# A change to a kernel

A Trainium2 kernel in Tile for eight cores. Each change is traced through the code before it is run; then its result is given, and at the end why.

## The inputs

From the reference program:

~~~python
D_MODEL = 1024
BATCH = 1
SEQ = 1024
DEPTH = 1
GRID_W = 64
CTX_LEN = 256
NA_HEADS = 8
NA_DH = 64
NA_W = NA_HEADS * NA_DH
NA_KH = 8
NA_KW = 16
GDN_HEADS = 4
GDN_DK = 128
GDN_DV = 128
GDN_W = GDN_HEADS * GDN_DV
GDN_QKV_W = 2 * GDN_HEADS * GDN_DK + GDN_W
GDN_CHUNK = 64
CONV_K = 5
ROPE_AXIS_DIM = GDN_DK // 2
ROPE_BASE = 10000.0
EPS = 1e-6
MIX_W = NA_W + GDN_W
IN_WIDTHS = (NA_W, NA_W, NA_W, NA_W, GDN_QKV_W, GDN_W, 2 * GDN_HEADS, 2 * GDN_HEADS)
IN_DIM = sum(IN_WIDTHS)
IN_SPLITS = tuple(int(s) for s in np.cumsum(IN_WIDTHS)[:-1])
kernel_name = 'hybrid_natten_gdn_diffusion_block'
_drawn_inputs = setup_float32
def setup_float32(seed: int = 0) -> dict:
    key = jax.random.key(0)
    ks = jax.random.split(key, 16)
    f32 = jnp.float32
    nrm = lambda kk, shape, s: jax.random.normal(kk, shape, f32) * s
    x = nrm(ks[0], (BATCH, SEQ, D_MODEL), 1.0)
    c = nrm(ks[1], (BATCH, D_MODEL), 1.0)
    ctx = nrm(ks[2], (BATCH, CTX_LEN, D_MODEL), 1.0)
    c_ctx = nrm(ks[3], (D_MODEL,), 1.0)
    w_ada = nrm(ks[4], (DEPTH, D_MODEL, 3 * D_MODEL), 0.5 * D_MODEL ** -0.5)
    b_ada = nrm(ks[5], (DEPTH, 3 * D_MODEL), 0.01)
    g_pre = 1.0 + nrm(ks[6], (DEPTH, D_MODEL), 0.02)
    g_post = 1.0 + nrm(ks[7], (DEPTH, D_MODEL), 0.02)
    w_in = nrm(ks[8], (DEPTH, D_MODEL, IN_DIM), D_MODEL ** -0.5)
    conv_w = nrm(ks[9], (DEPTH, CONV_K, GDN_QKV_W), CONV_K ** -0.5)
    rpb = nrm(ks[10], (DEPTH, NA_HEADS, 2 * NA_KH - 1, 2 * NA_KW - 1), 0.1)
    A_log = jnp.log(jax.random.uniform(ks[11], (DEPTH, 2, GDN_HEADS), f32, 1.0, 16.0))
    dt = jnp.exp(jax.random.uniform(ks[12], (DEPTH, 2, GDN_HEADS), f32,
                                    math.log(1e-3), math.log(1e-1)))
    dt_bias = dt + jnp.log(-jnp.expm1(-dt))
    gdn_norm_w = 1.0 + nrm(ks[13], (DEPTH, GDN_DV), 0.02)
    w_out = nrm(ks[14], (DEPTH, MIX_W, D_MODEL), MIX_W ** -0.5)
    return {'x': x, 'c': c, 'ctx': ctx, 'c_ctx': c_ctx, 'w_ada': w_ada, 'b_ada': b_ada,
            'g_pre': g_pre, 'g_post': g_post, 'w_in': w_in, 'conv_w': conv_w, 'rpb': rpb,
            'A_log': A_log, 'dt_bias': dt_bias, 'gdn_norm_w': gdn_norm_w, 'w_out': w_out}
def setup_float32(seed=0):
    import zlib
    import numpy as np
    out = dict(_drawn_inputs(seed))
    spreads = {}
    factors = {'b_ada': 4.821, 'g_pre': 6.551, 'g_post': 8.0, 'rpb': 8.0, 'gdn_norm_w': 8.0}
    for name, (base, spread) in spreads.items():
        noise = np.random.default_rng([zlib.crc32(name.encode()), seed]).standard_normal(out[name].shape)
        drawn = base * np.exp(spread * noise) if base else spread * noise
        out[name] = jnp.asarray(drawn.astype(out[name].dtype))
    for name, factor in factors.items():
        out[name] = (out[name] * factor).astype(out[name].dtype)
    return out
def setup_inputs():
    return {k: jnp.asarray(v).astype(jnp.bfloat16) for k, v in setup_float32(0).items()}
~~~

## The kernel

This version passes the check below. Parts that the changes do not touch are left out, as marked.

~~~python
import numpy as np
import ml_dtypes
from concourse import mybir
import concourse.bass as bass
from concourse.libnrt import get_dma_mask_from_physical, logical_to_physical_core_id
from concourse.kernels.custom_comms.mesh import (
    tile_mesh_allgather_device,
    tile_mesh_alltoall_device,
)
AF = mybir.ActivationFunctionType
ALU = mybir.AluOpType
AX = mybir.AxisListType
BF = mybir.dt.bfloat16
HF = mybir.dt.float16
F32 = mybir.dt.float32
NEG = -1.0e30
G8 = [list(range(8))]
KSET = [(0, 4), (0, 4), (0, 5), (1, 6), (2, 7), (3, 8), (4, 8), (4, 8)]
LEVELS = [1, 2, 4, 8, 16, 32, 64]
def input_shard_spec():
    a8 = ("core_a", "core_b", "hbm")
    return {"w_ada": (None, None, a8), "x": (None, a8, None), "ctx": (None, a8, None)}
def _bf(a):
    return np.ascontiguousarray(np.asarray(a, np.float32).astype(ml_dtypes.bfloat16))
def _hf(a):
    return np.ascontiguousarray(np.asarray(a, np.float32).astype(np.float16))
def _mkap(ap, dims):
    from concourse.ap import AP
    return AP(tensor=ap.tensor, offset=ap.offset, ap=dims)
def _peers(arm):
    base = arm.logical - arm.logical % 8
    def to(r):
        ph = logical_to_physical_core_id(base + r, arm.node_id_4)
        return ph % 8, get_dma_mask_from_physical(int(arm) % 128, ph)
    return arm.logical % 8, to
def _tables():
    t = {}
    eye = np.eye(128, dtype=np.float32)
    rev = eye[::-1].copy()
    dirc = np.zeros((2, 128, 2), np.float32)
    dirc[0, :, 1] = 1
    dirc[1, :, 0] = 1
    permt = np.stack([eye, rev])
    t["dirf"] = np.concatenate([permt, dirc], 2)
    t["perm"] = _hf(permt)
    tok = np.arange(1024)
    inv = 10000.0 ** (-np.arange(0, 64, 2, dtype=np.float64) / 64)
    ar = (tok // 64)[:, None] * inv[None, :]
    ac = (tok % 64)[:, None] * inv[None, :]
    C = np.concatenate([np.cos(ar), np.cos(ar), np.cos(ac), np.cos(ac)], 1)
    S = np.concatenate([-np.sin(ar), np.sin(ar), -np.sin(ac), np.sin(ac)], 1)
    rope = np.zeros((2, 128, 2, 4, 128), np.float32)
    for d in range(2):
        for n, T in enumerate((C, S)):
            rope[d, :, n] = T[512 * d:512 * d + 512].reshape(4, 128, 128).transpose(1, 0, 2)
    t["rope"] = _hf(rope.reshape(2, 128, 1024))
    j = np.arange(128)
    tri = (j[:, None] <= j[None, :]).astype(np.float32)
    t["tri"] = tri
    t["cb"] = _bf(np.concatenate([eye, rev, np.where(j[None, :] >= j[:, None], 0.0, NEG)], 1))
    lm = np.zeros((128, 7, 64), np.float32)
    for l, b in enumerate(LEVELS):
        nb = np.arange(64) // b
        lm[:, l, :] = -1.0 * ((j[:, None] // b) == (2 * nb[None, :] + 1))
    t["ch"] = _hf(np.concatenate([eye, rev, lm.reshape(128, 448)], 1))
    deltas = [(-3, 0), (-2, 0), (-1, 0), (0, 0), (1, 0), (2, 0), (3, 0),
              (-2, 1), (-1, 1), (0, 1), (1, 1), (2, 1)]
    nm = np.zeros((128, 12, 128), np.float32)
    for bi, (dl, mk) in enumerate(deltas):
        qa, qc = j // 64, j % 64
        kb, kc = qa, qc
        cs = np.clip(qc - 8, 0, 48)
        ok = (kc[None, :] >= cs[:, None]) & (kc[None, :] < cs[:, None] + 16)
        if mk:
            dr = 2 * dl + kb[None, :] - qa[:, None]
            ok &= (dr >= -4) & (dr <= 3)
        nm[:, bi, :] = np.where(ok, 0.0, NEG)
    t["nmask"] = _bf(nm)
    return t
def kernel(tc, ins, outs):
    nc = tc.nc
    out = outs[0]
    T = _tables()
    D = {k: nc.inline_tensor(v, name="tb_" + k) for k, v in T.items()}
    sy = nc.sync
    pid = sy.partition_id()
    dr = sy.snap(pid % 2)
    hd = sy.snap(pid // 2)
    pid_v = nc.vector.partition_id()
    dr_v = nc.vector.snap(pid_v % 2)
    pid_a = nc.scalar.partition_id()
    dr_a = nc.scalar.snap(pid_a % 2)
    pid_p = nc.gpsimd.partition_id()
    pid_t = nc.tensor.partition_id()
    dr_t = nc.tensor.snap(pid_t % 2)
    bcol = nc.vector.snap(dr_v * 4 + pid_v // 2)
    from contextlib import ExitStack
    with ExitStack() as es:
        sb = es.enter_context(tc.sbuf_pool(name="sb", bufs=1))
        ps = es.enter_context(tc.psum_pool(name="ps", bufs=4))
        ps2 = es.enter_context(tc.psum_pool(name="ps2", bufs=2))
        dp = es.enter_context(tc.tile_pool(name="dp", bufs=1, space=bass.MemoryType.DRAM))
        tmp = es.enter_context(tc.sbuf_pool(name="tmp", bufs=1))
        def bank(dt=F32, name="b"):
            return ps.tile([128, 512 if dt == F32 else 1024], dt, name=name, tag="b")
        def t_(shape, dt=HF, name=None, tag=None):
            return sb.tile(shape, dt, name=name, tag=tag or name)
        aq = nc.scalar
        cb = t_([128, 384], BF, name="cb")
        aq.dma_start(out=cb[:], in_=D["cb"][:, :])
        identb, revb, negm = cb[:, 0:128], cb[:, 128:256], cb[:, 256:384]
        pv = t_([48, 128], BF, name="pv")
        aq.dma_start(out=pv[0:8, :], in_=ins["c"][0].rearrange("(k p) -> k p", p=128))
        aq.dma_start(out=pv[8:16, :], in_=ins["c_ctx"].rearrange("(k p) -> k p", p=128))
        wada = t_([128, 8, 384], BF, name="wada")
        sy.dma_start(out=wada[:], in_=ins["w_ada"][0].rearrange("(k p) n -> p k n", p=128))
        aq.dma_start(out=pv[16:40, :], in_=ins["b_ada"][0].rearrange("(k p) -> k p", p=128))
        aq.dma_start(out=pv[40:48, :], in_=ins["g_pre"][0].rearrange("(k p) -> k p", p=128))
        xt = t_([128, 1024], BF, name="xt")
        sy.dma_start(out=xt[:], in_=ins["x"][0])
        ct = t_([32, 1024], BF, name="ct")
        sy.dma_start(out=ct[:], in_=ins["ctx"][0])
        ch = t_([128, 704], name="ch")
        ident, rev = ch[:, 0:128], ch[:, 128:256]
        lmask = ch[:, 256:704].rearrange("p (l c) -> p l c", l=7)
        sy.dma_start(out=ch[:], in_=D["ch"][:, :])
        wv = ins["w_in"][0].rearrange("(k p) n -> p k n", p=128)
        wg = t_([128, 8, 3, 128], BF, name="wg")
        cwr = t_([15, 128], BF, name="cwr")
        gpr = t_([8, 128], BF, name="gpr")
        alog = t_([128, 2], BF, name="alog")
        def ldg(s):
            sy.dma_start(out=wg[:, :, s, :], in_=wv[:, :, bass.ds(hd * 128 + (2048 + 512 * s), 128)])
        sy.dma_start(out=alog[:, 0:1], in_=ins["A_log"][0].rearrange("d h -> (d h)")[bass.ds(dr * 4 + hd, 1)].partition_broadcast(128))
        sy.dma_start(out=alog[:, 1:2], in_=ins["dt_bias"][0].rearrange("d h -> (d h)")[bass.ds(dr * 4 + hd, 1)].partition_broadcast(128))
# ... lines 136 to 138 left out
        sy.dma_start(out=gpr[:], in_=ins["g_post"][0].rearrange("(k p) -> k p", p=128))
# ... lines 140 to 142 left out
        sy.dma_start(out=perm[:], in_=D["perm"][bass.ds(dr, 1)].rearrange("o p n -> (o p) n"))
        dirf = t_([128, 130], F32, name="dirf")
        sy.dma_start(out=dirf[:], in_=D["dirf"][bass.ds(dr, 1)].rearrange("o p n -> (o p) n"))
# ... lines 146 to 148 left out
        nhalf = t_([128, 16], F32, name="nhalf")
# ... lines 150 to 157 left out
        scr = dp.tile([1, 640], BF, name="scr")
        nc.gpsimd.dma_start(out=scr[:, :], in_=zpad[:])
        rawx = t_([128, 3, 516], name="rawx")
# ... lines 161 to 164 left out
        def pt_(shape, name, dt=F32):
            return sb.tile(shape, dt, name=name)
# ... lines 167 to 183 left out
        junk = tmp.tile([128, 1024], BF, name="junk", tag="junk", bufs=2)
        junk2 = tmp.tile([128, 1024], BF, name="junkb", tag="junk", bufs=2)
# ... lines 186 to 200 left out
        pX = ps2.tile([128, 1024], F32, name="pX", tag="na")
        pC = bank(F32, "pC")
        for k in range(8):
            nc.tensor.matmul(pX[:, k * 128:(k + 1) * 128], xt[:, k * 128:(k + 1) * 128], PdX[:], start=True, stop=True)
            nc.tensor.matmul(pC[:, k * 32:(k + 1) * 32], ct[:, k * 128:(k + 1) * 128], PdC[:], start=True, stop=True)
        madd = t_([128, 24, 2], F32, name="madd")
        nc.vector.tensor_tensor(out=madd[:], in0=mall[:].rearrange("p r (j v) -> p (r j) v", v=2),
                                in1=pvs[:, 16:40].unsqueeze(2).to_broadcast([128, 24, 2]), op=ALU.add)
        Gm = t_([128, 8, 2], F32, name="Gm")
        nc.vector.scalar_tensor_tensor(out=Gm[:], in0=madd[:, 8:16, :], scalar=1.0, in1=pvs[:, 40:48].unsqueeze(2).to_broadcast([128, 8, 2]),
                                       op0=ALU.add, op1=ALU.mult)
        hs = [t_([128, 4, 160], name=f"hs{h}") for h in range(2)]
        hT = [t_([128, 8, 4, 160], name=f"hT{h}") for h in range(2)]
        for k in range(8):
            for v, (src_, lo, hi) in enumerate(((pX[:, k * 128:(k + 1) * 128], 0, 128), (pC[:, k * 32:(k + 1) * 32], 128, 160))):
                if (k + v) % 2 == 0:
                    nc.scalar.activation(out=hs[k // 4][:, k % 4, lo:hi], in_=src_, func=AF.Identity,
                                         scale=Gm[:, k, v:v + 1], bias=madd[:, k, v:v + 1])
                else:
                    nc.vector.tensor_scalar(out=hs[k // 4][:, k % 4, lo:hi], in0=src_, scalar1=Gm[:, k, v:v + 1],
                                            scalar2=madd[:, k, v:v + 1], op0=ALU.mult, op1=ALU.add)
        with tc.collective(replica_groups=G8, sems=2, stream="hT", shared_outs=[hT[0][:], hT[1][:]]) as cc:
            incs = []
            for h in range(2):
                incs.append(cc.remote_dma_broadcast_einops(hT[h][:].rearrange("p r k c -> p r (k c)"), hs[h][:].rearrange("p k c -> p (k c)"),
                                                           remote_sem=cc.sems[h], repeat="R p f -> S p R f"))
            trig = cc.last_trigger
            for h in range(2):
                cc.wait_inc(cc.sems[h], incs[h], acquire=[hT[h][:]])
        wqk = t_([128, 8, 128], BF, name="wqk")
        wtm = t_([128, 8, 208], BF, name="wtm")
        ropet = t_([128, 1024], name="ropet")
        tri = t_([128, 128], F32, name="tri")
        nmask = t_([128, 12, 128], BF, name="nmask")
        gnw = t_([128, 128], BF, name="gnw")
        wout = t_([128, 8, 1024], BF, name="wout")
# ... lines 237 to 239 left out
        sy.dma_start(out=wtm[:, :, 0:64], in_=wv[:, :, bass.ds(pid * 64 + 1024, 64)])
        sy.dma_start(out=wtm[:, :, 64:128], in_=wv[:, :, bass.ds(pid * 64 + 1536, 64)])
        sy.dma_start(out=wtm[:, :, 128:192], in_=wv[:, :, bass.ds(pid * 64 + 3584, 64)])
        sy.dma_start(out=wtm[:, :, 192:208], in_=wv[:, :, 4096:4112])
        rope = ropet[:].rearrange("p (t a c) -> p t a c", t=2, a=4)
        sy.dma_start(out=ropet[:], in_=D["rope"][bass.ds(dr, 1)].rearrange("o p n -> (o p) n"))
        sy.dma_start(out=wqk[:, :, 0:64], in_=wv[:, :, bass.ds(pid * 64, 64)])
        sy.dma_start(out=wqk[:, :, 64:128], in_=wv[:, :, bass.ds(pid * 64 + 512, 64)])
        sy.dma_start(out=tri[:], in_=D["tri"][:, :])
        sy.dma_start(out=nmask[:], in_=D["nmask"][:, :, :])
        sy.dma_start(out=gnw[:], in_=ins["gdn_norm_w"][0].partition_broadcast(128))
        sy.dma_start(out=wout[:], in_=ins["w_out"][0].rearrange("(k p) n -> p k n", p=128))
        cwp = bank(F32, "cwp")
        nc.tensor.matmul(cwp[:, 0:15], cwr[:], identb[0:15, 0:15], start=True, stop=True)
        cw = t_([128, 15], F32, name="cw")
        nc.vector.tensor_copy(out=cw[:], in_=cwp[:, 0:15])
        wd = t_([128, 15, 128], name="wd")
        for a in (5, 6, 7, 8, 9, 0, 1, 2, 3, 4, 10, 11, 12, 13, 14):
            nc.vector.tensor_scalar(out=wd[:, a, :], in0=ident, scalar1=cw[:, a:a + 1], scalar2=None, op0=ALU.mult)
        al = pt_([128, 2], "al")
        nc.vector.tensor_copy(out=al[:], in_=alog[:])
        eA = pt_([128, 1], "eA")
        nc.scalar.activation(out=eA[:], in_=al[:, 0:1], func=AF.Exp)
        gpp = bank(BF, "gpp")
        nc.tensor.transpose(gpp[:, 0:8], gpr[:], identb[0:8, 0:8])
        ggc = pt_([128, 8], "ggc")
        nc.vector.tensor_tensor(out=ggc[:], in0=gpp[:, 0:8], in1=madd[:, 16:24, 0], op=ALU.mult)
        gdg = t_([128, 8, 128], name="gdg")
        for k in range(8):
            nc.vector.tensor_scalar(out=gdg[:, k, :], in0=ident[:], scalar1=ggc[:, k:k + 1], scalar2=None, op0=ALU.mult)
        grow = t_([128, 1024], F32, name="grow")
        for h in range(2):
# ... lines 272 to 283 left out
        DT = [t_([128, 5, 128], name=f"DT{g}") for g in range(2)]
# ... lines 285 to 291 left out
        O = t_([128, 3, 4, 128], name="O")
        R = t_([128, 3, 4, 128], name="R")
        C = t_([128, 3, 2, 128], name="C")
# ... lines 295 to 301 left out
        def QN(n, d):
            return chunk(0, n, d)
        ec = [0]
        def evac(out, in_):
            if ec[0] % 2 == 0:
                nc.scalar.copy(out=out, in_=in_)
            else:
                nc.vector.tensor_copy(out=out, in_=in_)
            ec[0] += 1
        def hx(k, lo, n):
            return hT[k // 4][:, lo:lo + n, k % 4, 0:128]
        def proj_x(s, dst):
            pj = bank(F32, "pj")
            for k in range(8):
                nc.tensor.matmul(pj[:].rearrange("p (a b) -> p a b", b=128), wg[:, k, s, :], hT[k // 4][:, bass.ds(dr_t * 4, 4), k % 4, 0:128], start=k == 0, stop=k == 7)
            evac(dst, pj[:])
        def proj_c(s, dst):
            pj = bank(F32, "pj")
            for k in range(8):
                nc.tensor.matmul(pj[:, 0:256], wg[:, k, s, :], hc[:, k, :], start=k == 0, stop=k == 7)
            evac(dst, pj[:, 0:256])
        def conv(s, ctx):
            pc = bank(F32, "pc")
            raw, dst, ln = (rawc, C, 2) if ctx else (rawx, O, 4)
            for a in range(ln):
                for tap in range(5):
                    nc.tensor.matmul(pc[:, a * 128:(a + 1) * 128], raw[:, s, a * 128 + tap:a * 128 + tap + 128], wd[:, s * 5 + tap, :], start=tap == 0, stop=tap == 4)
            nc.scalar.activation(out=dst[:, s], in_=pc[:, 0:ln * 128].rearrange("p (a b) -> p a b", b=128), func=AF.Silu)
        zs = t_([128, 8, 128], name="zs")
        ba = t_([128, 10, 16], F32, name="ba")
        def tokproj(n):
            pz = bank(F32, "pz")
            pzv = pz[:, 0:416].rearrange("p (a c) -> p a c", a=2)
            for a in range(2):
                for k in range(8):
                    h = hc[:, k, a * 128:(a + 1) * 128] if n < 2 else hT[k // 4][:, n + a - 2, k % 4, 0:128]
                    nc.tensor.matmul(pz[:, a * 208:(a + 1) * 208], h, wtm[:, k, :], start=k == 0, stop=k == 7)
            if n >= 2:
                nc.scalar.activation(out=zs[:, n - 2:n, :], in_=pzv[:, :, 64:192], func=AF.Silu)
            for a in range(2):
                t, last, o = (a, 1, 0) if n < 2 else (n + a - 2, 7, 2)
                nc.vector.tensor_copy(out=ba[:, bass.ds(dr_v * (last - 2 * t) + (t + o), 1), :], in_=pzv[:, a:a + 1, 192:208])
            nc.vector.tensor_copy(out=Vaug[:, n:n + 2, :], in_=pzv[:, :, 0:64])
        sk = t_([128, 3, 4], F32, name="sk")
        def sumsq(src, dst, n, mul):
            for a in range(n):
                jk = tmp.tile([128, 128], HF, name="jk", tag="jk", bufs=2)
# ... lines 349 to 354 left out
        def do_rope(xv):
            r1_ = tmp.tile([128, 4, 128], HF, name="r1_", tag="r1_", bufs=2)
            r2_ = tmp.tile([128, 4, 128], HF, name="r2_", tag="r2_", bufs=2)
# ... lines 358 to 366 left out
        def na_proj(g):
            n = 512 if g < 2 else 256
            pj = bank(F32, "pj")
            for k in range(8):
                if g < 2:
                    nc.tensor.matmul(pj[:].rearrange("p (a b) -> p a b", b=128), wqk[:, k, :], hx(k, 4 * g, 4), start=k == 0, stop=k == 7)
                else:
                    nc.tensor.matmul(pj[:, 0:256], wqk[:, k, :], hc[:, k, :], start=k == 0, stop=k == 7)
            if g < 2:
                nc.scalar.mul(out=qa[:, g * 512:g * 512 + n], in_=pj[0:64, 0:n], mul=0.125)
            nc.vector.tensor_copy(out=ka[:, g * 512:g * 512 + n], in_=pj[64:128, 0:n])
        for s in (1, 0, 2):
            proj_x(s, rawx[:, s, 2:514])
        ph = bank(F32, "ph")
        for s in range(3):
            for k in range(8):
                e = hT[k // 4][:, 3, k % 4, 126:128]
                e = _mkap(e, [list(e.ap[0]), [640 - 126, 2], [1, 2]])
                nc.tensor.matmul(ph[:, 4 * s:4 * s + 4].rearrange("p (a b) -> p a b", a=2), wg[:, k, s, :], e, start=k == 0, stop=k == 7)
        phv = ph[:, 0:12].rearrange("p (s t) -> p s t", t=4)
        nc.vector.tensor_scalar(out=rawx[:, :, 0:2], in0=phv[:, :, 0:2], scalar1=dirf[:, 128:129], scalar2=None, op0=ALU.mult)
        nc.vector.tensor_scalar(out=rawx[:, :, 514:516], in0=phv[:, :, 2:4], scalar1=dirf[:, 129:130], scalar2=None, op0=ALU.mult)
        hc = t_([128, 8, 256], name="hc")
        for h in range(2):
            nc.vector.tensor_copy(out=hc[:, 4 * h:4 * h + 4, :].rearrange("p k (s c) -> p s k c", c=32), in_=hT[h][:, :, :, 128:160])
        conv(1, False)
        conv(0, False)
        conv(2, False)
        proj_c(1, rawc[:, 1, 2:258])
        proj_c(2, rawc[:, 2, 2:258])
# ... lines 397 to 404 left out
        with tc.collective(replica_groups=G8, sems=1, stream="pair", shared_outs=[R[:]]) as cc:
            for arm in tc.SwitchCoreId([mybir.EngineType.Pool], n=512):
                r, to = _peers(arm)
                pp, mm = to(r ^ 1)
                cc.remote_dma(R[:], O[:], remote_sem=cc.sems[0], pid=pp, routing_id=arm.pa.rid, dma_engine_mask=mm)
                cc.wait_inc(cc.sems[0], bin(mm).count("1"), acquire=[R[:]])
        for n in range(0, 10, 2):
            tokproj(n)
# ... lines 413 to 420 left out
        nc.scalar.activation(out=beta[:], in_=gps[:, 0:10], func=AF.Tanh, scale=0.5)
        nc.vector.tensor_scalar(out=beta[:], in0=beta[:], scalar1=0.5, scalar2=0.5, op0=ALU.mult, op1=ALU.add)
        sp = pt_([128, 10], "sp")
        nc.scalar.activation(out=sp[:], in_=gps[:, 10:20], func=AF.Softplus, bias=al[:, 1:2])
        for g in range(3):
            na_proj(g)
        Xm = [t_([128, 7, 5, 128], name=f"Xm{g}", tag=f"hT{g}") for g in range(2)]
        for g in range(2):
            for l in range(7):
                nc.gpsimd.memset(Xm[g][:, l], 0.0)
        gg = pt_([128, 10], "gg")
        nc.vector.tensor_scalar(out=gg[:], in0=sp[:], scalar1=eA[:, 0:1], scalar2=-1.0, op0=ALU.mult, op1=ALU.mult)
        gp = bank(F32, "gp")
# ... lines 434 to 445 left out
        for lo, hi in ((0, 4), (4, 8), (8, 10)):
# ... lines 447 to 455 left out
        for (lo, hi, src0) in ((0, 4, 0), (4, 7, 4), (7, 11, 1), (11, 12, 5)):
# ... lines 457 to 464 left out
        for lo in range(0, 10, 2):
# ... lines 466 to 495 left out
        AQ = t_([128, 10, 2, 128], name="AQ")
        def mk_AQ(n):
            pk = bank(F32, "pkk")
            w = 2 if n >= 2 else 1
            nc.tensor.matmul(pk[:, 0:w * 128], kqT[:, n, 0, :], kqT[:, n, 0:w, :].rearrange("p a b -> p (a b)"), start=True, stop=True)
            nc.vector.scalar_tensor_tensor(out=AQ[:, n, 0:w, :], in0=pk[:, 0:w * 128].rearrange("p (a b) -> p a b", b=128), scalar=beta[:, n:n + 1],
                                           in1=dec[:, n:n + 1, :].to_broadcast([128, w, 128]), op0=ALU.mult, op1=ALU.mult)
        qkT = AQ[:, :, 1, :]
        a2i = t_([128, 8, 256], name="a2i")
        for i in range(8):
            nc.vector.tensor_copy(out=a2i[:, i:i + 1, 192:256], in_=zs[:, i:i + 1, 64:128])
        nm = pt_([128, 8], "nm")
        rcp = pt_([128, 8], "rcp")
        sums = pt_([128, 8], "sums")
        def na_geo(i):
            j0, j1 = KSET[i]
# ... lines 512 to 515 left out
        def na_S(i):
            j0, nk, b0, W = na_geo(i)
            pS = ps2.tile([128, 1024], F32, name="pSc", tag="na")
            qi = qa[:, i * 128:(i + 1) * 128]
            nc.tensor.matmul(pS[:, 0:512], identb, Bq[:, b0:b0 + 4, :].rearrange("p a b -> p (a b)"), start=True, stop=False)
            nc.tensor.matmul(pS[:, 0:512], qi, ka[:, j0 * 128:j0 * 128 + 512], start=False, stop=True)
            if nk == 5:
                nc.tensor.matmul(pS[:, 512:640], qi, ka[:, j0 * 128 + 512:j0 * 128 + 640], start=True, stop=False)
                nc.tensor.matmul(pS[:, 512:640], identb, Bq[:, b0 + 4, :], start=False, stop=True)
            nc.tensor.matmul(pS[:, nk * 128:W], qi, ka[:, 1024:1280], start=True, stop=True)
            nc.vector.tensor_reduce(out=nm[:, i:i + 1], in_=pS[:, 0:W], axis=AX.X, op=ALU.max, negate=True)
            P = tmp.tile([128, 896], HF, name="P", tag="P", bufs=2)
            nc.scalar.activation(out=P[:, 0:W], in_=pS[:, 0:W], func=AF.Exp, bias=nm[:, i:i + 1], accum_out=sums[:, i:i + 1])
            Ps[i] = P
        def na_T(i):
# ... lines 531 to 534 left out
            PT = tmp.tile([128, 896], HF, name="PT", tag="PT", bufs=2)
# ... lines 536 to 540 left out
        def na_O(i):
            j0, nk, b0, W = na_geo(i)
            PT = PTs[i]
            pO = bank(F32, "pO")
            vch = [j0 + a + 2 for a in range(nk)] + [0, 1]
            for a, vc in enumerate(vch):
                nc.tensor.matmul(pO[:, 0:64], PT[:, a * 128:(a + 1) * 128], Vaug[:, vc, :], start=a == 0, stop=a == nk + 1)
            nc.vector.reciprocal(out=rcp[:, i:i + 1], in_=sums[:, i:i + 1])
            nc.vector.scalar_tensor_tensor(out=a2i[:, i:i + 1, 0:64], in0=pO[:, 0:64].unsqueeze(1), scalar=rcp[:, i:i + 1], in1=zs[:, i:i + 1, 0:64], op0=ALU.mult, op1=ALU.mult)
        def half(ap, b, par):
            return ap.rearrange("p (n t b) -> p t n b", t=2, b=b)[:, par]
        def halves(ap, b, par):
            return ap.rearrange("p a (n t b) -> p t (a n) b", t=2, b=b)[:, par]
        def inv_X(l, b, g):
            px = bank(F32, "px")
# ... lines 556 to 559 left out
        def inv_D(l, b, g):
            pd = bank(F32, "pdd")
            nc.tensor.matmul(pd[:, 0:320].rearrange("p (n b) -> p n b", b=b), ident, halves(Dm[g][:], b, 0), start=True, stop=False)
            for a in range(5):
                o = pd[:, a * 64:(a + 1) * 64].rearrange("p (n b) -> p n b", b=b)
                nc.tensor.matmul(o, DT[g][:, a, :], half(Xm[g][:, l, a, :], b, 0), start=False, stop=a == 4)
            nc.scalar.copy(out=halves(Dm[g][:], b, 0), in_=pd[:, 0:320].rearrange("p (n b) -> p n b", b=b))
            if l < 6:
                pe = bank(F32, "pe")
                nc.tensor.matmul(pe[:, 0:320].rearrange("p (n b) -> p n b", b=b), ident, halves(DT[g][:], b, 1), start=True, stop=False)
                for a in range(5):
                    o = pe[:, a * 64:(a + 1) * 64].rearrange("p (n b) -> p n b", b=b)
                    nc.tensor.matmul(o, Xm[g][:, l, a, :], half(DT[g][:, a, :], b, 1), start=False, stop=a == 4)
                nc.vector.tensor_copy(out=halves(DT[g][:], b, 1), in_=pe[:, 0:320].rearrange("p (n b) -> p n b", b=b))
        Yt = t_([128, 10, 128], name="Yt")
        ZT = t_([128, 10, 128], name="ZT")
        Mt = t_([128, 10, 128], name="Mt")
        QT = t_([128, 10, 128], name="QT")
        def v5(p, lo, hi):
            return p[:, lo * 128:hi * 128].rearrange("p (a b) -> p a b", b=128)
        def yz1(g):
            lo, hi = g * 5, g * 5 + 5
            p1 = ps2.tile([128, 1024], F32, name="p1", tag="na")
            for n in range(lo, hi):
                nc.tensor.matmul(p1[:, (n - lo) * 128:(n - lo + 1) * 128], Dm[g][:, n - lo, :], bkd[:, n, :], start=True, stop=True)
            nc.scalar.copy(out=Yt[:, lo:hi, :], in_=v5(p1, 0, 5))
            lx = max(lo, 2)
            p3 = ps2.tile([128, 1024], F32, name="p3", tag="na")
            for n in range(lx, hi):
                nc.tensor.matmul(p3[:, (n - lo) * 128:(n - lo + 1) * 128], Dm[g][:, n - lo, :], qkT[:, n, :], start=True, stop=True)
            nc.vector.tensor_copy(out=ZT[:, lx:hi, :], in_=v5(p3, lx - lo, 5))
        def yz2(g):
            lo, hi = g * 5, g * 5 + 5
            lx = max(lo, 2)
            p2 = ps2.tile([128, 1024], F32, name="p2", tag="na")
            for n in range(lo, hi):
                nc.tensor.matmul(p2[:, (n - lo) * 128:(n - lo + 1) * 128], nkg[:, n, :], Yt[:, n, :], start=True, stop=True)
            nc.scalar.copy(out=Mt[:, lo:hi, :], in_=v5(p2, 0, 5))
            p4 = ps2.tile([128, 1024], F32, name="p4", tag="na")
            for n in range(lx, hi):
                o = p4[:, (n - lo) * 128:(n - lo + 1) * 128]
                nc.tensor.matmul(o, nkg[:, n, :], ZT[:, n, :], start=True, stop=False)
                nc.tensor.matmul(o, qd[:, n, :], perm[:], start=False, stop=True)
            nc.vector.tensor_copy(out=QT[:, lx:hi, :], in_=v5(p4, lx - lo, 5))
        St = [t_([128, 128], name=f"St{n}") for n in range(10)]
        def scan(n):
# ... lines 606 to 613 left out
            if n >= 2:
                po = bank(F32, "po")
                nc.tensor.matmul(po[:, 0:128], ZT[:, n, :], vp[:, n, :], start=True, stop=False)
                nc.tensor.matmul(po[:, 0:128], QT[:, n, :], St[n][:], start=False, stop=True)
                nc.scalar.copy(out=a2i[:, bass.ds(dr_a * (7 - 2 * (n - 2)) + n - 2, 1), 64:192], in_=po[:, 0:128].unsqueeze(1))
        na_S(0)
        for n in range(5):
            mk_AQ(n)
# ... lines 622 to 640 left out
            inv_D(l, b, 1)
            if fill2[l][1]:
                fill2[l][1]()
        yz1(1)
        yz2(1)
        for n in range(5, 10):
            scan(n)
        a2o = t_([128, 8, 256], name="a2o")
        tile_mesh_alltoall_device(tc, a2o[:], a2i[:], "R p S f -> S p R f", replica_groups=G8)
        po = bank(F32, "pog")
        for h in range(4):
            nc.tensor.matmul(po[:, h * 128:(h + 1) * 128], ident[:], a2o[:, 2 * h, 64:192], start=True, stop=False)
            nc.tensor.matmul(po[:, h * 128:(h + 1) * 128], rev[:], a2o[:, 2 * h + 1, 64:192], start=False, stop=True)
        gz = t_([128, 4, 128], name="gz")
        nc.vector.tensor_tensor(out=gz[:].rearrange("p h (t c) -> p h t c", t=2), in0=a2o[:, :, 192:256].rearrange("p (h t) c -> p h t c", t=2), in1=gnw[:].rearrange("p (t c) -> p t c", t=2).unsqueeze(1).to_broadcast([128, 4, 2, 64]), op=ALU.mult)
        sso = pt_([128, 4], "sso")
        for h in range(4):
            junk = tmp.tile([128, 1024], BF, name="junk2", tag="junk", bufs=2)
            nc.scalar.activation(out=junk[:, 0:128], in_=po[:, h * 128:(h + 1) * 128], func=AF.Square, accum_out=sso[:, h:h + 1])
        nc.gpsimd.tensor_scalar(out=sso[:], in0=sso[:], scalar1=1.0 / 128, scalar2=1e-6, op0=ALU.mult, op1=ALU.add)
        nc.gpsimd.tensor_tensor(out=sso[:], in0=sso[:], in1=nhalf[:, 0:4], op=ALU.pow)
        mg = t_([128, 4, 128], name="mg")
        for h in range(4):
            nc.vector.scalar_tensor_tensor(out=mg[:, h, :], in0=po[:, h * 128:(h + 1) * 128], scalar=sso[:, h:h + 1], in1=gz[:, h, :], op0=ALU.mult, op1=ALU.mult)
        pmx = bank(HF, "pmx")
        for m in range(4):
            nc.tensor.transpose(pmx[0:64, m * 128:(m + 1) * 128], a2o[:, 2 * m, 0:64], ident[:])
            nc.tensor.transpose(pmx[64:128, m * 128:(m + 1) * 128], a2o[:, 2 * m + 1, 0:64], ident[:])
        for h in range(4):
            nc.tensor.transpose(pmx[:, (4 + h) * 128:(5 + h) * 128], mg[:, h, :], ident[:])
        mixT = t_([128, 8, 128], name="mixT")
        nc.vector.tensor_copy(out=mixT[:, 0:4, :], in_=pmx[:, 0:512].rearrange("p (a b) -> p a b", b=128))
        nc.vector.tensor_copy(out=mixT[:, 4:8, :], in_=pmx[:, 512:1024].rearrange("p (a b) -> p a b", b=128))
        py = []
        ssy = pt_([128, 2], "ssy")
        for h in range(2):
            p = bank(F32, "py")
            for m in range(8):
                nc.tensor.matmul(p[:, :], mixT[:, m, :], wout[:, m, h * 512:(h + 1) * 512], start=m == 0, stop=m == 7)
            junk = tmp.tile([128, 1024], BF, name="junk3", tag="junk", bufs=2)
            nc.scalar.activation(out=junk[:, 0:512], in_=p[:, :], func=AF.Square, accum_out=ssy[:, h:h + 1])
            py.append(p)
        rsy = pt_([128, 1], "rsy")
        nc.gpsimd.tensor_tensor(out=rsy[:], in0=ssy[:, 0:1], in1=ssy[:, 1:2], op=ALU.add)
        nc.gpsimd.tensor_scalar(out=rsy[:], in0=rsy[:], scalar1=1.0 / 1024, scalar2=1e-6, op0=ALU.mult, op1=ALU.add)
        nc.gpsimd.tensor_tensor(out=rsy[:], in0=rsy[:], in1=nhalf[:, 0:1], op=ALU.pow)
        res = t_([128, 1024], F32, name="res", tag="wada")
        resb = t_([128, 1024], BF, name="resb")
        for h in range(2):
            cs = slice(h * 512, (h + 1) * 512)
            nc.vector.scalar_tensor_tensor(out=res[:, cs], in0=py[h][:, :], scalar=rsy[:, 0:1], in1=grow[:, cs], op0=ALU.mult, op1=ALU.mult)
            nc.vector.tensor_tensor(out=resb[:, cs], in0=res[:, cs], in1=xt[:, cs], op=ALU.add)
        fin = t_([128, 8, 1024], BF, name="fin")
        tile_mesh_allgather_device(tc, fin[:], resb[:], "R p f -> S p R f", replica_groups=G8)
        nc.sync.dma_start(out=out[0].rearrange("(r p) f -> p r f", p=128), in_=fin[:])
~~~

## The check

Each version is built for the chip and then run in the instruction-level simulator with its race detector on. The run must end, and the outputs must be finite and agree with the reference within bounds. A version can fail by a data race, a semaphore race, a deadlock, NaN or inf, wrong values, a read of memory that it has not written, or a refusal by the build. The simulator fills memory that was never written with NaN and refuses most reads of bytes that still belong to an earlier tile. Tile gives a tile its slot at its first write; tiles of one tag take their slots in the order in which the code first writes them, while other ready work may be reordered; a deadlock over slots is found when the kernel is built.

## Change 1, to the kernel above

~~~diff
--- before.py
+++ after.py
@@ -33,6 +33,10 @@
         ph = logical_to_physical_core_id(base + r, arm.node_id_4)
         return ph % 8, get_dma_mask_from_physical(int(arm) % 128, ph)
     return arm.logical % 8, to
+def _arrivals(arm):
+    base = arm.logical - arm.logical % 8
+    me = int(arm) % 128
+    return sum(bin(get_dma_mask_from_physical(logical_to_physical_core_id(base + q, arm.node_id_4), me)).count("1") for q in range(8))
 def _tables():
     t = {}
     eye = np.eye(128, dtype=np.float32)
@@ -83,17 +87,6 @@
     T = _tables()
     D = {k: nc.inline_tensor(v, name="tb_" + k) for k, v in T.items()}
     sy = nc.sync
-    pid = sy.partition_id()
-    dr = sy.snap(pid % 2)
-    hd = sy.snap(pid // 2)
-    pid_v = nc.vector.partition_id()
-    dr_v = nc.vector.snap(pid_v % 2)
-    pid_a = nc.scalar.partition_id()
-    dr_a = nc.scalar.snap(pid_a % 2)
-    pid_p = nc.gpsimd.partition_id()
-    pid_t = nc.tensor.partition_id()
-    dr_t = nc.tensor.snap(pid_t % 2)
-    bcol = nc.vector.snap(dr_v * 4 + pid_v // 2)
     from contextlib import ExitStack
     with ExitStack() as es:
         sb = es.enter_context(tc.sbuf_pool(name="sb", bufs=1))
@@ -107,7 +100,7 @@
             return sb.tile(shape, dt, name=name, tag=tag or name)
         aq = nc.scalar
         cb = t_([128, 384], BF, name="cb")
-        aq.dma_start(out=cb[:], in_=D["cb"][:, :])
+        sy.dma_start(out=cb[:], in_=D["cb"][:, :])
         identb, revb, negm = cb[:, 0:128], cb[:, 128:256], cb[:, 256:384]
         pv = t_([48, 128], BF, name="pv")
         aq.dma_start(out=pv[0:8, :], in_=ins["c"][0].rearrange("(k p) -> k p", p=128))
@@ -124,6 +117,17 @@
         ident, rev = ch[:, 0:128], ch[:, 128:256]
         lmask = ch[:, 256:704].rearrange("p (l c) -> p l c", l=7)
         sy.dma_start(out=ch[:], in_=D["ch"][:, :])
+        pid = sy.partition_id()
+        dr = sy.snap(pid % 2)
+        hd = sy.snap(pid // 2)
+        pid_v = nc.vector.partition_id()
+        dr_v = nc.vector.snap(pid_v % 2)
+        pid_a = nc.scalar.partition_id()
+        dr_a = nc.scalar.snap(pid_a % 2)
+        pid_p = nc.gpsimd.partition_id()
+        pid_t = nc.tensor.partition_id()
+        dr_t = nc.tensor.snap(pid_t % 2)
+        bcol = nc.vector.snap(dr_v * 4 + pid_v // 2)
         wv = ins["w_in"][0].rearrange("(k p) n -> p k n", p=128)
         wg = t_([128, 8, 3, 128], BF, name="wg")
         cwr = t_([15, 128], BF, name="cwr")
@@ -209,23 +213,23 @@
         Gm = t_([128, 8, 2], F32, name="Gm")
         nc.vector.scalar_tensor_tensor(out=Gm[:], in0=madd[:, 8:16, :], scalar=1.0, in1=pvs[:, 40:48].unsqueeze(2).to_broadcast([128, 8, 2]),
                                        op0=ALU.add, op1=ALU.mult)
-        hs = [t_([128, 4, 160], name=f"hs{h}") for h in range(2)]
-        hT = [t_([128, 8, 4, 160], name=f"hT{h}") for h in range(2)]
+        hs = [t_([128, 2, 160], name=f"hs{h}") for h in range(4)]
+        hT = [t_([128, 8, 2, 160], name=f"hT{h}") for h in range(4)]
         for k in range(8):
             for v, (src_, lo, hi) in enumerate(((pX[:, k * 128:(k + 1) * 128], 0, 128), (pC[:, k * 32:(k + 1) * 32], 128, 160))):
-                if (k + v) % 2 == 0:
-                    nc.scalar.activation(out=hs[k // 4][:, k % 4, lo:hi], in_=src_, func=AF.Identity,
+                if k // 2 in (0, 2):
+                    nc.scalar.activation(out=hs[k // 2][:, k % 2, lo:hi], in_=src_, func=AF.Identity,
                                          scale=Gm[:, k, v:v + 1], bias=madd[:, k, v:v + 1])
                 else:
-                    nc.vector.tensor_scalar(out=hs[k // 4][:, k % 4, lo:hi], in0=src_, scalar1=Gm[:, k, v:v + 1],
-                                            scalar2=madd[:, k, v:v + 1], op0=ALU.mult, op1=ALU.add)
-        with tc.collective(replica_groups=G8, sems=2, stream="hT", shared_outs=[hT[0][:], hT[1][:]]) as cc:
+                    hsd = nc.vector.tensor_scalar(out=hs[k // 2][:, k % 2, lo:hi], in0=src_, scalar1=Gm[:, k, v:v + 1],
+                                                  scalar2=madd[:, k, v:v + 1], op0=ALU.mult, op1=ALU.add)
+        with tc.collective(replica_groups=G8, sems=4, stream="hT", shared_outs=[h[:] for h in hT]) as cc:
             incs = []
-            for h in range(2):
+            for h in range(4):
                 incs.append(cc.remote_dma_broadcast_einops(hT[h][:].rearrange("p r k c -> p r (k c)"), hs[h][:].rearrange("p k c -> p (k c)"),
                                                            remote_sem=cc.sems[h], repeat="R p f -> S p R f"))
             trig = cc.last_trigger
-            for h in range(2):
+            for h in range(4):
                 cc.wait_inc(cc.sems[h], incs[h], acquire=[hT[h][:]])
         wqk = t_([128, 8, 128], BF, name="wqk")
         wtm = t_([128, 8, 208], BF, name="wtm")
@@ -254,12 +258,15 @@
         cw = t_([128, 15], F32, name="cw")
         nc.vector.tensor_copy(out=cw[:], in_=cwp[:, 0:15])
         wd = t_([128, 15, 128], name="wd")
+        es2 = ExitStack()
+        es2.enter_context(tc.issue_after(hsd.ins))
         for a in (5, 6, 7, 8, 9, 0, 1, 2, 3, 4, 10, 11, 12, 13, 14):
             nc.vector.tensor_scalar(out=wd[:, a, :], in0=ident, scalar1=cw[:, a:a + 1], scalar2=None, op0=ALU.mult)
         al = pt_([128, 2], "al")
         nc.vector.tensor_copy(out=al[:], in_=alog[:])
         eA = pt_([128, 1], "eA")
         nc.scalar.activation(out=eA[:], in_=al[:, 0:1], func=AF.Exp)
+        es2.close()
         gpp = bank(BF, "gpp")
         nc.tensor.transpose(gpp[:, 0:8], gpr[:], identb[0:8, 0:8])
         ggc = pt_([128, 8], "ggc")
@@ -309,11 +316,11 @@
                 nc.vector.tensor_copy(out=out, in_=in_)
             ec[0] += 1
         def hx(k, lo, n):
-            return hT[k // 4][:, lo:lo + n, k % 4, 0:128]
+            return hT[k // 2][:, lo:lo + n, k % 2, 0:128]
         def proj_x(s, dst):
             pj = bank(F32, "pj")
             for k in range(8):
-                nc.tensor.matmul(pj[:].rearrange("p (a b) -> p a b", b=128), wg[:, k, s, :], hT[k // 4][:, bass.ds(dr_t * 4, 4), k % 4, 0:128], start=k == 0, stop=k == 7)
+                nc.tensor.matmul(pj[:].rearrange("p (a b) -> p a b", b=128), wg[:, k, s, :], hT[k // 2][:, bass.ds(dr_t * 4, 4), k % 2, 0:128], start=k == 0, stop=k == 7)
             evac(dst, pj[:])
         def proj_c(s, dst):
             pj = bank(F32, "pj")
@@ -334,7 +341,7 @@
             pzv = pz[:, 0:416].rearrange("p (a c) -> p a c", a=2)
             for a in range(2):
                 for k in range(8):
-                    h = hc[:, k, a * 128:(a + 1) * 128] if n < 2 else hT[k // 4][:, n + a - 2, k % 4, 0:128]
+                    h = hc[:, k, a * 128:(a + 1) * 128] if n < 2 else hT[k // 2][:, n + a - 2, k % 2, 0:128]
                     nc.tensor.matmul(pz[:, a * 208:(a + 1) * 208], h, wtm[:, k, :], start=k == 0, stop=k == 7)
             if n >= 2:
                 nc.scalar.activation(out=zs[:, n - 2:n, :], in_=pzv[:, :, 64:192], func=AF.Silu)
@@ -380,15 +387,15 @@
         ph = bank(F32, "ph")
         for s in range(3):
             for k in range(8):
-                e = hT[k // 4][:, 3, k % 4, 126:128]
-                e = _mkap(e, [list(e.ap[0]), [640 - 126, 2], [1, 2]])
+                e = hT[k // 2][:, 3, k % 2, 126:128]
+                e = _mkap(e, [list(e.ap[0]), [320 - 126, 2], [1, 2]])
                 nc.tensor.matmul(ph[:, 4 * s:4 * s + 4].rearrange("p (a b) -> p a b", a=2), wg[:, k, s, :], e, start=k == 0, stop=k == 7)
         phv = ph[:, 0:12].rearrange("p (s t) -> p s t", t=4)
         nc.vector.tensor_scalar(out=rawx[:, :, 0:2], in0=phv[:, :, 0:2], scalar1=dirf[:, 128:129], scalar2=None, op0=ALU.mult)
         nc.vector.tensor_scalar(out=rawx[:, :, 514:516], in0=phv[:, :, 2:4], scalar1=dirf[:, 129:130], scalar2=None, op0=ALU.mult)
         hc = t_([128, 8, 256], name="hc")
-        for h in range(2):
-            nc.vector.tensor_copy(out=hc[:, 4 * h:4 * h + 4, :].rearrange("p k (s c) -> p s k c", c=32), in_=hT[h][:, :, :, 128:160])
+        for h in range(4):
+            nc.vector.tensor_copy(out=hc[:, 2 * h:2 * h + 2, :].rearrange("p k (s c) -> p s k c", c=32), in_=hT[h][:, :, :, 128:160])
         conv(1, False)
         conv(0, False)
         conv(2, False)
@@ -424,7 +431,7 @@
         nc.scalar.activation(out=sp[:], in_=gps[:, 10:20], func=AF.Softplus, bias=al[:, 1:2])
         for g in range(3):
             na_proj(g)
-        Xm = [t_([128, 7, 5, 128], name=f"Xm{g}", tag=f"hT{g}") for g in range(2)]
+        Xm = [t_([128, 7, 5, 128], name=f"Xm{g}") for g in range(2)]
         for g in range(2):
             for l in range(7):
                 nc.gpsimd.memset(Xm[g][:, l], 0.0)
@@ -501,9 +508,9 @@
             nc.vector.scalar_tensor_tensor(out=AQ[:, n, 0:w, :], in0=pk[:, 0:w * 128].rearrange("p (a b) -> p a b", b=128), scalar=beta[:, n:n + 1],
                                            in1=dec[:, n:n + 1, :].to_broadcast([128, w, 128]), op0=ALU.mult, op1=ALU.mult)
         qkT = AQ[:, :, 1, :]
-        a2i = t_([128, 8, 256], name="a2i")
-        for i in range(8):
-            nc.vector.tensor_copy(out=a2i[:, i:i + 1, 192:256], in_=zs[:, i:i + 1, 64:128])
+        ani = t_([128, 8, 128], name="ani")
+        agi = t_([128, 8, 128], name="agi")
+        nc.vector.tensor_copy(out=ani[:, :, 64:128], in_=zs[:, :, 64:128])
         nm = pt_([128, 8], "nm")
         rcp = pt_([128, 8], "rcp")
         sums = pt_([128, 8], "sums")
@@ -546,7 +553,7 @@
             for a, vc in enumerate(vch):
                 nc.tensor.matmul(pO[:, 0:64], PT[:, a * 128:(a + 1) * 128], Vaug[:, vc, :], start=a == 0, stop=a == nk + 1)
             nc.vector.reciprocal(out=rcp[:, i:i + 1], in_=sums[:, i:i + 1])
-            nc.vector.scalar_tensor_tensor(out=a2i[:, i:i + 1, 0:64], in0=pO[:, 0:64].unsqueeze(1), scalar=rcp[:, i:i + 1], in1=zs[:, i:i + 1, 0:64], op0=ALU.mult, op1=ALU.mult)
+            nc.vector.scalar_tensor_tensor(out=ani[:, i:i + 1, 0:64], in0=pO[:, 0:64].unsqueeze(1), scalar=rcp[:, i:i + 1], in1=zs[:, i:i + 1, 0:64], op0=ALU.mult, op1=ALU.mult)
         def half(ap, b, par):
             return ap.rearrange("p (n t b) -> p t n b", t=2, b=b)[:, par]
         def halves(ap, b, par):
@@ -615,7 +622,7 @@
                 po = bank(F32, "po")
                 nc.tensor.matmul(po[:, 0:128], ZT[:, n, :], vp[:, n, :], start=True, stop=False)
                 nc.tensor.matmul(po[:, 0:128], QT[:, n, :], St[n][:], start=False, stop=True)
-                nc.scalar.copy(out=a2i[:, bass.ds(dr_a * (7 - 2 * (n - 2)) + n - 2, 1), 64:192], in_=po[:, 0:128].unsqueeze(1))
+                nc.scalar.copy(out=agi[:, bass.ds(dr_a * (7 - 2 * (n - 2)) + n - 2, 1), :], in_=po[:, 0:128].unsqueeze(1))
         na_S(0)
         for n in range(5):
             mk_AQ(n)
@@ -641,55 +648,82 @@
             inv_D(l, b, 1)
             if fill2[l][1]:
                 fill2[l][1]()
+        ano = t_([128, 8, 128], name="ano")
+        tile_mesh_alltoall_device(tc, ano[:], ani[:], "R p S f -> S p R f", replica_groups=G8, stream="na")
         yz1(1)
         yz2(1)
+        gz = t_([128, 4, 128], name="gz")
+        nc.vector.tensor_tensor(out=gz[:].rearrange("p h (t c) -> p h t c", t=2), in0=ano[:, :, 64:128].rearrange("p (h t) c -> p h t c", t=2),
+                                in1=gnw[:].rearrange("p (t c) -> p t c", t=2).unsqueeze(1).to_broadcast([128, 4, 2, 64]), op=ALU.mult)
+        mixT = t_([128, 4, 128], name="mixT")
+        mixG = t_([128, 4, 128], name="mixG")
         for n in range(5, 10):
             scan(n)
-        a2o = t_([128, 8, 256], name="a2o")
-        tile_mesh_alltoall_device(tc, a2o[:], a2i[:], "R p S f -> S p R f", replica_groups=G8)
+        pmx = bank(HF, "pmx")
+        for m in range(4):
+            nc.tensor.transpose(pmx[0:64, m * 128:(m + 1) * 128], ano[:, 2 * m, 0:64], ident[:])
+            nc.tensor.transpose(pmx[64:128, m * 128:(m + 1) * 128], ano[:, 2 * m + 1, 0:64], ident[:])
+        nc.vector.tensor_copy(out=mixT[:], in_=pmx[:, 0:512].rearrange("p (a b) -> p a b", b=128))
+        py = ps2.tile([128, 1024], F32, name="py", tag="na")
+        for h in range(2):
+            for m in range(4):
+                nc.tensor.matmul(py[:, h * 512:(h + 1) * 512], mixT[:, m, :], wout[:, m, h * 512:(h + 1) * 512], start=m == 0, stop=False)
+        ago = t_([128, 8, 128], name="ago")
+        tile_mesh_alltoall_device(tc, ago[:], agi[:], "R p S f -> S p R f", replica_groups=G8, stream="gdn")
         po = bank(F32, "pog")
         for h in range(4):
-            nc.tensor.matmul(po[:, h * 128:(h + 1) * 128], ident[:], a2o[:, 2 * h, 64:192], start=True, stop=False)
-            nc.tensor.matmul(po[:, h * 128:(h + 1) * 128], rev[:], a2o[:, 2 * h + 1, 64:192], start=False, stop=True)
-        gz = t_([128, 4, 128], name="gz")
-        nc.vector.tensor_tensor(out=gz[:].rearrange("p h (t c) -> p h t c", t=2), in0=a2o[:, :, 192:256].rearrange("p (h t) c -> p h t c", t=2), in1=gnw[:].rearrange("p (t c) -> p t c", t=2).unsqueeze(1).to_broadcast([128, 4, 2, 64]), op=ALU.mult)
-        sso = pt_([128, 4], "sso")
+            nc.tensor.matmul(po[:, h * 128:(h + 1) * 128], ident[:], ago[:, 2 * h, :], start=True, stop=False)
+            nc.tensor.matmul(po[:, h * 128:(h + 1) * 128], rev[:], ago[:, 2 * h + 1, :], start=False, stop=True)
+        sso = [pt_([128, 2], f"sso{i}") for i in range(2)]
+        rso = pt_([128, 4], "rso")
+        for h in range(2):
+            jk = tmp.tile([128, 128], HF, name="jko", tag="jk", bufs=2)
+            nc.scalar.activation(out=jk[:], in_=po[:, h * 128:(h + 1) * 128], func=AF.Square, accum_out=sso[0][:, h:h + 1])
+        og = t_([128, 4, 128], name="og")
+        for h in range(2, 4):
+            jk = tmp.tile([128, 128], HF, name="jko", tag="jk", bufs=2)
+            nc.vector.tensor_copy(out=og[:, h, :], in_=po[:, h * 128:(h + 1) * 128])
+            nc.vector.scalar_tensor_tensor(out=jk[:], in0=og[:, h, :], scalar=1.0, in1=og[:, h, :], op0=ALU.mult, op1=ALU.mult, accum_out=sso[1][:, h - 2:h - 1])
+        for i in range(2):
+            nc.vector.tensor_scalar(out=rso[:, 2 * i:2 * i + 2], in0=sso[i][:], scalar1=1.0 / 128, scalar2=1e-6, op0=ALU.mult, op1=ALU.add)
+        nc.gpsimd.tensor_tensor(out=rso[:], in0=rso[:], in1=nhalf[:, 0:4], op=ALU.pow)
+        mg = t_([128, 4, 128], name="mg")
+        nc.vector.tensor_tensor(out=mg[:], in0=po[:].rearrange("p (a b) -> p a b", b=128), in1=gz[:], op=ALU.mult)
+        dg = t_([128, 4, 128], name="dg")
         for h in range(4):
-            junk = tmp.tile([128, 1024], BF, name="junk2", tag="junk", bufs=2)
-            nc.scalar.activation(out=junk[:, 0:128], in_=po[:, h * 128:(h + 1) * 128], func=AF.Square, accum_out=sso[:, h:h + 1])
-        nc.gpsimd.tensor_scalar(out=sso[:], in0=sso[:], scalar1=1.0 / 128, scalar2=1e-6, op0=ALU.mult, op1=ALU.add)
-        nc.gpsimd.tensor_tensor(out=sso[:], in0=sso[:], in1=nhalf[:, 0:4], op=ALU.pow)
-        mg = t_([128, 4, 128], name="mg")
+            nc.vector.tensor_scalar(out=dg[:, h, :], in0=ident, scalar1=rso[:, h:h + 1], scalar2=None, op0=ALU.mult)
+        pmg = bank(F32, "pmg")
         for h in range(4):
-            nc.vector.scalar_tensor_tensor(out=mg[:, h, :], in0=po[:, h * 128:(h + 1) * 128], scalar=sso[:, h:h + 1], in1=gz[:, h, :], op0=ALU.mult, op1=ALU.mult)
-        pmx = bank(HF, "pmx")
-        for m in range(4):
-            nc.tensor.transpose(pmx[0:64, m * 128:(m + 1) * 128], a2o[:, 2 * m, 0:64], ident[:])
-            nc.tensor.transpose(pmx[64:128, m * 128:(m + 1) * 128], a2o[:, 2 * m + 1, 0:64], ident[:])
-        for h in range(4):
-            nc.tensor.transpose(pmx[:, (4 + h) * 128:(5 + h) * 128], mg[:, h, :], ident[:])
-        mixT = t_([128, 8, 128], name="mixT")
-        nc.vector.tensor_copy(out=mixT[:, 0:4, :], in_=pmx[:, 0:512].rearrange("p (a b) -> p a b", b=128))
-        nc.vector.tensor_copy(out=mixT[:, 4:8, :], in_=pmx[:, 512:1024].rearrange("p (a b) -> p a b", b=128))
-        py = []
+            nc.tensor.matmul(pmg[:, h * 128:(h + 1) * 128], mg[:, h, :], dg[:, h, :], start=True, stop=True)
+        for h in range(2):
+            evac(mixG[:, 2 * h:2 * h + 2, :], pmg[:, h * 256:(h + 1) * 256].rearrange("p (a b) -> p a b", b=128))
         ssy = pt_([128, 2], "ssy")
         for h in range(2):
-            p = bank(F32, "py")
-            for m in range(8):
-                nc.tensor.matmul(p[:, :], mixT[:, m, :], wout[:, m, h * 512:(h + 1) * 512], start=m == 0, stop=m == 7)
+            for m in range(4):
+                nc.tensor.matmul(py[:, h * 512:(h + 1) * 512], mixG[:, m, :], wout[:, 4 + m, h * 512:(h + 1) * 512], start=False, stop=m == 3)
             junk = tmp.tile([128, 1024], BF, name="junk3", tag="junk", bufs=2)
-            nc.scalar.activation(out=junk[:, 0:512], in_=p[:, :], func=AF.Square, accum_out=ssy[:, h:h + 1])
-            py.append(p)
+            nc.scalar.activation(out=junk[:, 0:512], in_=py[:, h * 512:(h + 1) * 512], func=AF.Square, accum_out=ssy[:, h:h + 1])
         rsy = pt_([128, 1], "rsy")
-        nc.gpsimd.tensor_tensor(out=rsy[:], in0=ssy[:, 0:1], in1=ssy[:, 1:2], op=ALU.add)
-        nc.gpsimd.tensor_scalar(out=rsy[:], in0=rsy[:], scalar1=1.0 / 1024, scalar2=1e-6, op0=ALU.mult, op1=ALU.add)
+        nc.vector.tensor_tensor(out=rsy[:], in0=ssy[:, 0:1], in1=ssy[:, 1:2], op=ALU.add)
+        nc.vector.tensor_scalar(out=rsy[:], in0=rsy[:], scalar1=1.0 / 1024, scalar2=1e-6, op0=ALU.mult, op1=ALU.add)
         nc.gpsimd.tensor_tensor(out=rsy[:], in0=rsy[:], in1=nhalf[:, 0:1], op=ALU.pow)
-        res = t_([128, 1024], F32, name="res", tag="wada")
-        resb = t_([128, 1024], BF, name="resb")
-        for h in range(2):
-            cs = slice(h * 512, (h + 1) * 512)
-            nc.vector.scalar_tensor_tensor(out=res[:, cs], in0=py[h][:, :], scalar=rsy[:, 0:1], in1=grow[:, cs], op0=ALU.mult, op1=ALU.mult)
-            nc.vector.tensor_tensor(out=resb[:, cs], in0=res[:, cs], in1=xt[:, cs], op=ALU.add)
-        fin = t_([128, 8, 1024], BF, name="fin")
-        tile_mesh_allgather_device(tc, fin[:], resb[:], "R p f -> S p R f", replica_groups=G8)
-        nc.sync.dma_start(out=out[0].rearrange("(r p) f -> p r f", p=128), in_=fin[:])
+        NP = 4
+        resb = [t_([128, 1024 // NP], BF, name=f"resb{c}") for c in range(NP)]
+        fin = [t_([128, 8, 1024 // NP], BF, name=f"fin{c}") for c in range(NP)]
+        for c in range(NP):
+            cs = slice(c * (1024 // NP), (c + 1) * (1024 // NP))
+            res = tmp.tile([128, 1024 // NP], F32, name="res", tag="res", bufs=2)
+            nc.vector.scalar_tensor_tensor(out=res[:], in0=py[:, cs], scalar=rsy[:, 0:1], in1=grow[:, cs], op0=ALU.mult, op1=ALU.mult)
+            nc.vector.tensor_tensor(out=resb[c][:], in0=res[:], in1=xt[:, cs], op=ALU.add)
+        with tc.collective(replica_groups=G8, sems=NP, stream="fin", shared_outs=[f[:] for f in fin]) as cc:
+            for arm in tc.SwitchCoreId([mybir.EngineType.Pool], n=512):
+                r, to = _peers(arm)
+                pp, mm = to(0)
+                for c in range(NP):
+                    cc.remote_dma(fin[c][:, r, :], resb[c][:], remote_sem=cc.sems[c], pid=pp, routing_id=arm.pa.rid, dma_engine_mask=mm)
+                if r == 0:
+                    for c in range(NP):
+                        cc.wait_inc(cc.sems[c], _arrivals(arm), acquire=[fin[c][:]])
+        with tc.If(pid == 0):
+            for c in range(NP):
+                nc.sync.dma_start(out=out[0].rearrange("(r p) f -> p r f", p=128)[:, :, c * (1024 // NP):(c + 1) * (1024 // NP)], in_=fin[c][:])
~~~

### Trace

1. The hunks in diff order.
 - `_arrivals(arm)`: new; sums mask bits over eight senders towards this core.
 - Partition-id block: moved below the `ch` load. The `cb` load goes from the ACT queue to SP.
 - `hs`/`hT`: four tiles each, `[128,2,160]` and `[128,8,2,160]`; engine split by `k // 2`; `hsd` names a Vector op; four sems on stream `hT`.
 - `wd` and `al` ops are traced under `tc.issue_after(hsd.ins)`.
 - `hx`, `proj_x`, `tokproj`, `ph`, `hc` are reindexed to `k // 2`, `k % 2`.
 - `Xm` loses the tag `hT{g}`.
 - `a2i` splits into `ani` and `agi`, `a2o` into `ano` and `ago`, with streams `na` and `gdn`.
 - Tail: `py` is one two-bank `na` tile, with `mixT` first and `mixG` later; new `og`, `dg`, `pmg`, `sso` list, `rso`.
 - Final: four `resb`/`fin` pieces sent to core 0 only, and the output written under `tc.If(pid == 0)`.

2. Is a moved id used before its new place? Between the old and new places the loads are `cb`, `pv`, `wada`, `xt`, `ct` and `ch`, and none indexes by `pid`, `dr` or `hd`. The first use is `ldg`, after the block. Closed. The `cb` destination and bytes are unchanged.

3. Are all eight k blocks of `hs` written? k=0,1 go to `hs[0]` on ScalarE; k=2,3 to `hs[1]` on VectorE; k=4,5 to `hs[2]` on ScalarE; k=6,7 to `hs[3]` on VectorE. Each writes 0:128 and 128:160 of slot `k % 2`, so all 320 columns of every tile are filled. The last Vector op, k=7 v=1, leaves `hsd` bound. ScalarE and VectorE both read `pX`, where k=0..3 is one bank; Tile serialises two engines on one bank of a tensor.

4. Do send and receive shapes agree? `hs[h]` flattens to 320 and `hT[h]` to `p 8 320`. Four broadcasts use sems 0..3, and each wait takes `incs[h]` on its own sem with `acquire=[hT[h][:]]`. One sender slot per rank, no sem shared between pieces.

5. Does the hand-built edge pattern still land? For `hT[k//2][:, 3, k%2, 126:128]` the row is 2·160=320 elements. Adding 320−126=194 gives rank 4, the same k, columns 0 and 1. For k=0: 960+126=1086, plus 194 is 1280 = 4·320. For k=7: 960+160+126=1246, plus 194 is 1440 = 4·320+160. Correct, and dim 0 is the only partition step.

6. Does `hc` cover eight k? h=0..3 write `2h:2h+2`, from `[p,8,2,32]` into `p s k c` with s=8. Yes. `proj_x`, `hx` and `tokproj` use the same split, so no printed reader keeps `k // 4`.

7. Can `issue_after` make a cycle? The edges run from `hsd` to the `wd` multiplies and the `al` copy on VectorE. `hsd` needs `pC`, `Gm` and `madd`; none needs `wd` or `al`. `eA` is on ScalarE and gets no edge from the block. No cycle.

8. Space: `Xm` costs 2·7·5·128·2 = 17920 B more now that it has its own slots; `hT` stays 20480 B. `og` and `dg` add 2048 B, `res` 2048 B in `tmp`. `ani`+`agi`, `ano`+`ago`, `mixT`+`mixG`, `resb` and `fin` equal the old sizes. Growth is about 22 KB. The full total cannot be formed, since several allocations are left out; the large printed tiles (`wout` 16384, `fin` 16384, `hT` 20480, `Xm` 17920, and tens of 2 to 6 KB) suggest a total well below about 208 KiB.

9. Who fills `ani`? `zs` columns 64:128 go to 64:128 in one copy; `na_O(i)` fills 0:64 for i=0..7. The `na_O` calls sit in left-out lines, whose order is unchanged; the exchange moved only to after the inversion loop, and no printed `na_O` follows. `agi` gets 128 columns per scan n=2..9; for dr=0 the index is n−2 (0..7), for dr=1 it is 7−(n−2) (7..0). Complete before `ago`.

10. Do two exchanges and the early `gz` create a cross-core wait cycle? `ano` depends on `ani` alone, which depends on nothing from the second half's scans. VectorE may stall at `gz` or `mixT`, but every peer's `ani` is produced ahead of that point. The `gdn` exchange then follows `agi`. No cycle.

11. PSUM tail. `ps` has four banks and `ps2` 2·2 banks: eight. `py` takes an `na` slot after `p2`/`p4` and nothing later asks for that tag. For h=0, bank one: `mixT` m=0 has start, m=1..3 accumulate, then `mixG` m=0..3 have start False and the last stops; h=1 is likewise in the second bank. Could `pog` or `pmg` clear those bits? The Trainium skill's PSUM page says a starting matmul clears bits only in its own 2 KiB bank; those tiles lie in `ps` banks. ScalarE reads `py` only after the stop.

12. Is the norm algebra kept? `mg` = po·gz; `dg` = diag(rso). `pmg[i,j]` = Σp mg[p,i]·dg[p,j] = mg[j,i]·rso[j], the transpose of the old scaled `mg`. The order h matches `wout[:, 4+m]`. `sso[0]` covers heads 0,1 and `sso[1]` heads 2,3; both reach `rso` on VectorE before the GpSimd pow, which touches SBUF only. `og` avoids two PSUM inputs in one op. fp16 `mg` holds an unnormalised product; `ago` was already fp16 and gz is some hundreds at most, so overflow looks unlikely.

13. Final gather: does the wait count match? Sender r posts to core 0 with mask(r→0), one message per piece. `_arrivals` on core 0 sums popcounts of mask(q→0) for q=0..7, self included. The pair exchange already counts one message as `bin(mm).count("1")`. So sem c reaches exactly that sum once all eight land. Each piece has its own sem; rank r writes `fin[c][:, r, :]`, disjoint.

14. Do the other cores read unfilled `fin`? Their arms contain no wait, and nothing arrives. The only reader is the DMA under `tc.If(pid == 0)`, issued from SP, the engine that owns `pid`. On core 0 the acquire precedes it. Columns are 256c to 256c+256, all 1024 for c=0..3.

15. Does leaving `out` unwritten on seven cores matter? The old code wrote the full output on every core. Whether only core 0's copy is compared is not settled by the printed lines; if all copies are compared, NaN would show there. The one-core gather with its guard is consistent within itself.

16. Forecast: no certain fault stands. The riskiest access is the guarded read of `fin`, closed by `cc.wait_inc(cc.sems[c], _arrivals(arm), acquire=[fin[c][:]])` on rank 0 and by `tc.If(pid == 0)` elsewhere. Remaining doubt lies in the other cores' outputs and in a wait traced in only some arms. A pass is expected.

Verdict before the run: it passes the check (chance of passing: 72 in 100).

### Result

The version was refused by the build.

~~~text
ValueError: Not enough space for pool "sb" with 208.875 kb per partition, max_allocated=0 in MemoryType.SB. There was 207.8740234375 kb per partition left
Pool allocated at kernel.py:114
~~~

## Why change 1 failed

Another version passed the same check. Against the failing version:

~~~diff
--- before.py
+++ after.py
@@ -578,9 +578,9 @@
                     o = pe[:, a * 64:(a + 1) * 64].rearrange("p (n b) -> p n b", b=b)
                     nc.tensor.matmul(o, Xm[g][:, l, a, :], half(DT[g][:, a, :], b, 1), start=False, stop=a == 4)
                 nc.vector.tensor_copy(out=halves(DT[g][:], b, 1), in_=pe[:, 0:320].rearrange("p (n b) -> p n b", b=b))
-        Yt = t_([128, 10, 128], name="Yt")
-        ZT = t_([128, 10, 128], name="ZT")
-        Mt = t_([128, 10, 128], name="Mt")
+        Yt = t_([128, 10, 128], name="Yt", tag="wd")
+        ZT = t_([128, 10, 128], name="ZT", tag="rawx")
+        Mt = t_([128, 10, 128], name="Mt", tag="wada")
         QT = t_([128, 10, 128], name="QT")
         def v5(p, lo, hi):
             return p[:, lo * 128:hi * 128].rearrange("p (a b) -> p a b", b=128)
@@ -709,7 +709,7 @@
         nc.gpsimd.tensor_tensor(out=rsy[:], in0=rsy[:], in1=nhalf[:, 0:1], op=ALU.pow)
         NP = 4
         resb = [t_([128, 1024 // NP], BF, name=f"resb{c}") for c in range(NP)]
-        fin = [t_([128, 8, 1024 // NP], BF, name=f"fin{c}") for c in range(NP)]
+        fin = [t_([128, 8, 1024 // NP], BF, name=f"fin{c}", tag=f"hT{c}") for c in range(NP)]
         for c in range(NP):
             cs = slice(c * (1024 // NP), (c + 1) * (1024 // NP))
             res = tmp.tile([128, 1024 // NP], F32, name="res", tag="res", bufs=2)
~~~

The SBUF pools no longer fit, by the message: `sb` alone asks for 208.875 kb and 207.8740234375 kb is left. Tags share a slot sized to the largest tile; a tile with its own tag costs its full bytes.

Per partition, the change drops `tag=f"hT{g}"` from `Xm`, which rode in the old 10240-byte `hT` slots. The four new `hT` tiles still take 20480 bytes, so `Xm` adds 2·8960 = 17920. `og` and `dg` add 2048, and small statistics tiles about 64 if padded to 32 bytes: 20032 bytes, about 19.56 kb, in `sb`. `res` adds 2048 in `tmp`.

Working back, `sb` was about 189.3 kb; with the printed `tmp` tiles (15.5 kb) about 204.8 kb, which fits.

The repair puts `Yt`, `ZT`, `Mt` (2560 each) into `wd` (3840), `rawx` (3096), `wada` (6144), saving 7680. `fin` (4·4096) goes into the `hT{c}` slots of 5120, saving 16384. That is 23.5 kb: `sb` falls to about 185.4 and, with `tmp` now 17.5, about 202.9. Without the first hunk the sum would be about 210.4, and without the second about 218.9, so both are needed. Bytes really are freed; this is a cure.

On a chip. The build refuses this version, so no program exists and nothing reaches a chip.

The trace in hindsight. Step 8 went wrong. It counted the growth correctly ("about 22 KB"), then wrote that the large printed tiles "suggest a total well below about 208 KiB" without adding them. The `sb` tiles with printed shapes already come to roughly 166 KiB. Tiles whose allocation is left out but whose extent shows in their use (`kqT`, `Bq`, `ka`, `qa`, `Dm`, `bkd`, `nkg`, `vp`, `qd`, `dec`, `Vaug`) add nearly 29 KiB at two bytes an element. The printed `tmp` tiles add 17.5 KiB. That is about 212 KiB against the roughly 208 KiB usable in the Trainium skill's SBUF page.

The old tags `hT{g}` on `Xm` and `wada` on `res` were themselves a sign of a tight budget.

The doubts of steps 15 and 16, output written only on core 0 and a wait in one arm, remain in the passing version, so the check accepts both. In step 14, the declared wait itself holds no engine; core 0's later reads and writes of `fin` wait for the count, among them the output DMA.

To carry over. When a change removes a shared tag from a large tile, add its full bytes to a total summed over all pools, inferring unprinted shapes from how the tiles are used, before calling the space ample.
